# Filler matmuls on the Tensor engine before the second-half products after the last two layer norms that feed products

A Trainium2 kernel in raw Bass, reviewed for correctness before it was run.

## The reference

~~~python
import math
import jax, jax.numpy as jnp
from jax import lax
import numpy as np
D_MODEL = 1024
BATCH = 1
SEQ = 512
DEPTH = 4
DEC_BATCH = 8
DEC_SEQ = 8
PAST_LEN = 1024
PAGE_SIZE = 128
N_MIXERS = 3
N_GMLP_LAYERS = (DEPTH + 2) // 3
N_CONV_LAYERS = (DEPTH + 1) // 3
N_MLA_LAYERS = DEPTH // 3
ALPHA = (2.0 * DEPTH) ** 0.25
BETA = (8.0 * DEPTH) ** -0.25
LN_EPS = 1e-5
RMS_EPS = 1e-6
GMLP_DIM = 2 * D_MODEL
GMLP_GROUPS = 8
GMLP_CHUNK = 128
CONV_WIDTH = 31
MLA_HEADS = 8
MLA_Q_RANK = 384
MLA_KV_RANK = 256
MLA_NOPE = 128
MLA_ROPE = 64
MLA_V = 128
ROPE_THETA = 10000.0
Q_BLOCK = 128
MLA_SCALE = (MLA_NOPE + MLA_ROPE) ** -0.5
FFN_DIM = ((8 * D_MODEL + 3 * 256 - 1) // (3 * 256)) * 256
kernel_name = 'hybrid_gmlp_conformer_mla_adaln_deepnorm_step'
def layer_norm(x, g, b):
    xf = x.astype(jnp.float32)
    mu = jnp.mean(xf, -1, keepdims=True)
    var = jnp.mean(jnp.square(xf - mu), -1, keepdims=True)
    return ((xf - mu) * lax.rsqrt(var + LN_EPS)).astype(x.dtype) * g + b
def rms_norm(x, g):
    xf = x.astype(jnp.float32)
    return (xf * lax.rsqrt(jnp.mean(jnp.square(xf), -1, keepdims=True) + RMS_EPS)).astype(x.dtype) * g
def rope(x, pos):
    half = x.shape[-1] // 2
    inv = ROPE_THETA ** (-jnp.arange(half, dtype=jnp.float32) / half)
    ang = pos.astype(jnp.float32)[:, None] * inv[None, :]
    cos = jnp.cos(ang)[None, :, None, :].astype(x.dtype)
    sin = jnp.sin(ang)[None, :, None, :].astype(x.dtype)
    x1, x2 = x[..., :half], x[..., half:]
    return jnp.concatenate([x1 * cos - x2 * sin, x2 * cos + x1 * sin], -1)
def adaln(c, w, b):
    m = (jax.nn.silu(c) @ w + b).reshape(c.shape[0], 6, 1, D_MODEL)
    return m[:, 0], m[:, 1], m[:, 2], m[:, 3], m[:, 4], m[:, 5]
def swiglu_ffn(h, wg, wu, wd):
    return (jax.nn.silu(h @ wg) * (h @ wu)) @ wd
def gmlp_mixer(h, w_in, ln_g, ln_b, w_s, b_s, w_out):
    bsz, t, _ = h.shape
    z = jax.nn.gelu(h @ w_in, approximate=False)
    u, v = z[..., :GMLP_DIM], z[..., GMLP_DIM:]
    v = layer_norm(v, ln_g, ln_b)
    l = min(t, GMLP_CHUNK)
    n = t // l
    cg = GMLP_DIM // GMLP_GROUPS
    causal = jnp.tril(jnp.ones((l, l), dtype=bool))
    w = jnp.where(causal[None], w_s[:, :l, :l], 0)
    vc = v.reshape(bsz, n, l, GMLP_GROUPS, cg)
    mixed = jnp.einsum('gts,bnsgc->bntgc', w, vc) + b_s[:, :l].T[None, None, :, :, None]
    y = (u * mixed.reshape(bsz, t, GMLP_DIM)) @ w_out
    return y, v
def conv_module(h, ctx, w_pw1, b_pw1, w_dw, b_dw, ln_g, ln_b, w_pw2, b_pw2):
    a = h @ w_pw1 + b_pw1
    a = a[..., :D_MODEL] * jax.nn.sigmoid(a[..., D_MODEL:])
    full = jnp.concatenate([ctx, a], 1)
    y = lax.conv_general_dilated(full, w_dw[:, None, :], window_strides=(1,), padding='VALID',
                                 dimension_numbers=('NWC', 'WIO', 'NWC'),
                                 feature_group_count=D_MODEL) + b_dw
    y = jax.nn.silu(layer_norm(y, ln_g, ln_b))
    return y @ w_pw2 + b_pw2, full[:, -(CONV_WIDTH - 1):]
def mla_project(h, pos, w_down, g_q, g_kv, w_uq, w_uk):
    bsz, t, _ = h.shape
    d = h @ w_down
    q_lat = rms_norm(d[..., :MLA_Q_RANK], g_q)
    ckv = rms_norm(d[..., MLA_Q_RANK:MLA_Q_RANK + MLA_KV_RANK], g_kv)
    kr = rope(d[..., MLA_Q_RANK + MLA_KV_RANK:][:, :, None, :], pos)[:, :, 0]
    q = (q_lat @ w_uq).reshape(bsz, t, MLA_HEADS, MLA_NOPE + MLA_ROPE)
    q_abs = jnp.einsum('bthn,chn->bthc', q[..., :MLA_NOPE], w_uk)
    q_rope = rope(q[..., MLA_NOPE:], pos)
    return q_abs, q_rope, ckv, kr
def mla_out(ctx, w_uv, w_o):
    bsz, t = ctx.shape[:2]
    o = jnp.einsum('bthc,chv->bthv', ctx, w_uv).reshape(bsz, t, MLA_HEADS * MLA_V)
    return o @ w_o
def mla_prompt_attend(q_abs, q_rope, ckv, kr):
    bsz, t = q_abs.shape[:2]
    nb = t // Q_BLOCK
    qa = q_abs.reshape(bsz, nb, Q_BLOCK, MLA_HEADS, MLA_KV_RANK).swapaxes(0, 1)
    qr = q_rope.reshape(bsz, nb, Q_BLOCK, MLA_HEADS, MLA_ROPE).swapaxes(0, 1)
    key_pos = jnp.arange(t)
    def block(args):
        qa_b, qr_b, start = args
        s = (jnp.einsum('bqhc,bkc->bhqk', qa_b, ckv)
             + jnp.einsum('bqhr,bkr->bhqk', qr_b, kr)).astype(jnp.float32) * MLA_SCALE
        q_pos = start + jnp.arange(Q_BLOCK)
        s = jnp.where(key_pos[None, :] <= q_pos[:, None], s, -jnp.inf)
        p = jax.nn.softmax(s, -1).astype(ckv.dtype)
        return jnp.einsum('bhqk,bkc->bqhc', p, ckv)
    ctx = lax.map(block, (qa, qr, jnp.arange(nb) * Q_BLOCK))
    return ctx.swapaxes(0, 1).reshape(bsz, t, MLA_HEADS, MLA_KV_RANK)
def mla_sample_attend(q_abs, q_rope, ckv_new, kr_new, ckv_past, kr_past):
    t = q_abs.shape[1]
    p_len = ckv_past.shape[1]
    s_past = (jnp.einsum('bqhc,bkc->bhqk', q_abs, ckv_past)
              + jnp.einsum('bqhr,bkr->bhqk', q_rope, kr_past)).astype(jnp.float32) * MLA_SCALE
    s_new = (jnp.einsum('bqhc,bkc->bhqk', q_abs, ckv_new)
             + jnp.einsum('bqhr,bkr->bhqk', q_rope, kr_new)).astype(jnp.float32) * MLA_SCALE
    s_new = jnp.where(jnp.tril(jnp.ones((t, t), dtype=bool)), s_new, -jnp.inf)
    p = jax.nn.softmax(jnp.concatenate([s_past, s_new], -1), -1).astype(ckv_new.dtype)
    return (jnp.einsum('bhqk,bkc->bqhc', p[..., :p_len], ckv_past)
            + jnp.einsum('bhqk,bkc->bqhc', p[..., p_len:], ckv_new))
def setup_inputs(seed: int = 0) -> dict:
    key = jax.random.key(seed)
    ks = iter(jax.random.split(key, 48))
    f32 = jnp.float32
    def nrm(shape, scale):
        return jax.random.normal(next(ks), shape, f32) * scale
    def gain(shape):
        return 1.0 + nrm(shape, 0.01)
    n_pages = PAST_LEN // PAGE_SIZE
    n_pool = (DEC_BATCH * n_pages * 5) // 4
    d = D_MODEL
    inputs = {}
    inputs['x_prompt'] = nrm((BATCH, SEQ, d), 1.0)
    inputs['x_sample'] = nrm((DEC_BATCH, DEC_SEQ, d), 1.0)
    inputs['cache_ckv'] = nrm((N_MLA_LAYERS, n_pool, PAGE_SIZE, MLA_KV_RANK), 1.0)
    inputs['cache_krope'] = nrm((N_MLA_LAYERS, n_pool, PAGE_SIZE, MLA_ROPE), 1.0)
    inputs['state_conv'] = nrm((N_CONV_LAYERS, DEC_BATCH, CONV_WIDTH - 1, d), 0.5)
    perm = jax.random.permutation(next(ks), n_pool)[:DEC_BATCH * n_pages]
    inputs['page_table'] = perm.reshape(DEC_BATCH, n_pages).astype(jnp.int32)
    inputs['c_prompt'] = nrm((BATCH, d), 1.0)
    inputs['c_sample'] = nrm((DEC_BATCH, d), 1.0)
    inputs['ada_w'] = nrm((DEPTH, d, 6 * d), d ** -0.5)
    inputs['ada_b'] = nrm((DEPTH, 6 * d), 0.01)
    inputs['ln_mix_g'] = gain((DEPTH, d))
    inputs['ln_mix_b'] = nrm((DEPTH, d), 0.01)
    inputs['ln_ffn_g'] = gain((DEPTH, d))
    inputs['ln_ffn_b'] = nrm((DEPTH, d), 0.01)
    inputs['ffn_w_gate'] = nrm((DEPTH, d, FFN_DIM), d ** -0.5)
    inputs['ffn_w_up'] = nrm((DEPTH, d, FFN_DIM), d ** -0.5 * BETA)
    inputs['ffn_w_down'] = nrm((DEPTH, FFN_DIM, d), FFN_DIM ** -0.5 * BETA)
    inputs['gmlp_w_in'] = nrm((N_GMLP_LAYERS, d, 2 * GMLP_DIM), d ** -0.5)
    inputs['gmlp_ln_g'] = gain((N_GMLP_LAYERS, GMLP_DIM))
    inputs['gmlp_ln_b'] = nrm((N_GMLP_LAYERS, GMLP_DIM), 0.01)
    inputs['gmlp_w_s'] = nrm((N_GMLP_LAYERS, GMLP_GROUPS, GMLP_CHUNK, GMLP_CHUNK), GMLP_CHUNK ** -0.5)
    inputs['gmlp_b_s'] = 1.0 + nrm((N_GMLP_LAYERS, GMLP_GROUPS, GMLP_CHUNK), 0.1)
    inputs['gmlp_w_out'] = nrm((N_GMLP_LAYERS, GMLP_DIM, d), GMLP_DIM ** -0.5 * BETA)
    inputs['conv_w_pw1'] = nrm((N_CONV_LAYERS, d, 2 * d), d ** -0.5)
    inputs['conv_b_pw1'] = nrm((N_CONV_LAYERS, 2 * d), 0.01)
    inputs['conv_w_dw'] = nrm((N_CONV_LAYERS, CONV_WIDTH, d), CONV_WIDTH ** -0.5)
    inputs['conv_b_dw'] = nrm((N_CONV_LAYERS, d), 0.01)
    inputs['conv_ln_g'] = gain((N_CONV_LAYERS, d))
    inputs['conv_ln_b'] = nrm((N_CONV_LAYERS, d), 0.01)
    inputs['conv_w_pw2'] = nrm((N_CONV_LAYERS, d, d), d ** -0.5 * BETA)
    inputs['conv_b_pw2'] = nrm((N_CONV_LAYERS, d), 0.01)
    inputs['mla_w_down'] = nrm((N_MLA_LAYERS, d, MLA_Q_RANK + MLA_KV_RANK + MLA_ROPE), d ** -0.5)
    inputs['mla_g_q'] = gain((N_MLA_LAYERS, MLA_Q_RANK))
    inputs['mla_g_kv'] = gain((N_MLA_LAYERS, MLA_KV_RANK))
    inputs['mla_w_uq'] = nrm((N_MLA_LAYERS, MLA_Q_RANK, MLA_HEADS * (MLA_NOPE + MLA_ROPE)), MLA_Q_RANK ** -0.5)
    inputs['mla_w_uk'] = nrm((N_MLA_LAYERS, MLA_KV_RANK, MLA_HEADS, MLA_NOPE), MLA_KV_RANK ** -0.5)
    inputs['mla_w_uv'] = nrm((N_MLA_LAYERS, MLA_KV_RANK, MLA_HEADS, MLA_V), MLA_KV_RANK ** -0.5 * BETA)
    inputs['mla_w_o'] = nrm((N_MLA_LAYERS, MLA_HEADS * MLA_V, d), (MLA_HEADS * MLA_V) ** -0.5 * BETA)
    return inputs
def reference(x_prompt, x_sample, cache_ckv, cache_krope, state_conv, page_table, c_prompt, c_sample,
              ada_w, ada_b, ln_mix_g, ln_mix_b, ln_ffn_g, ln_ffn_b, ffn_w_gate, ffn_w_up, ffn_w_down,
              gmlp_w_in, gmlp_ln_g, gmlp_ln_b, gmlp_w_s, gmlp_b_s, gmlp_w_out,
              conv_w_pw1, conv_b_pw1, conv_w_dw, conv_b_dw, conv_ln_g, conv_ln_b, conv_w_pw2, conv_b_pw2,
              mla_w_down, mla_g_q, mla_g_kv, mla_w_uq, mla_w_uk, mla_w_uv, mla_w_o):
    dec_b = x_sample.shape[0]
    past_len = page_table.shape[1] * cache_ckv.shape[2]
    pos_p = jnp.arange(x_prompt.shape[1])
    pos_s = past_len + jnp.arange(x_sample.shape[1])
    xp, xs = x_prompt, x_sample
    ckv_p_rows, kr_p_rows, ckv_s_rows, kr_s_rows = [], [], [], []
    conv_p_states, conv_s_states, gmlp_v_rows = [], [], []
    for i in range(DEPTH):
        kind, j = i % N_MIXERS, i // N_MIXERS
        sh1p, sc1p, g1p, sh2p, sc2p, g2p = adaln(c_prompt, ada_w[i], ada_b[i])
        sh1s, sc1s, g1s, sh2s, sc2s, g2s = adaln(c_sample, ada_w[i], ada_b[i])
        hp = xp * (1 + sc1p) + sh1p
        hs = xs * (1 + sc1s) + sh1s
        if kind == 0:
            op, _ = gmlp_mixer(hp, gmlp_w_in[j], gmlp_ln_g[j], gmlp_ln_b[j], gmlp_w_s[j], gmlp_b_s[j], gmlp_w_out[j])
            os_, v_s = gmlp_mixer(hs, gmlp_w_in[j], gmlp_ln_g[j], gmlp_ln_b[j], gmlp_w_s[j], gmlp_b_s[j], gmlp_w_out[j])
            gmlp_v_rows.append(v_s)
        elif kind == 1:
            ctx0 = jnp.zeros((xp.shape[0], CONV_WIDTH - 1, D_MODEL), xp.dtype)
            op, st_p = conv_module(hp, ctx0, conv_w_pw1[j], conv_b_pw1[j], conv_w_dw[j], conv_b_dw[j],
                                   conv_ln_g[j], conv_ln_b[j], conv_w_pw2[j], conv_b_pw2[j])
            os_, st_s = conv_module(hs, state_conv[j], conv_w_pw1[j], conv_b_pw1[j], conv_w_dw[j], conv_b_dw[j],
                                    conv_ln_g[j], conv_ln_b[j], conv_w_pw2[j], conv_b_pw2[j])
            conv_p_states.append(st_p)
            conv_s_states.append(st_s)
        else:
            qa, qr, ckv, kr = mla_project(hp, pos_p, mla_w_down[j], mla_g_q[j], mla_g_kv[j], mla_w_uq[j], mla_w_uk[j])
            op = mla_out(mla_prompt_attend(qa, qr, ckv, kr), mla_w_uv[j], mla_w_o[j])
            ckv_p_rows.append(ckv)
            kr_p_rows.append(kr)
            qa, qr, ckv, kr = mla_project(hs, pos_s, mla_w_down[j], mla_g_q[j], mla_g_kv[j], mla_w_uq[j], mla_w_uk[j])
            ckv_past = cache_ckv[j, page_table].reshape(dec_b, past_len, MLA_KV_RANK)
            kr_past = cache_krope[j, page_table].reshape(dec_b, past_len, MLA_ROPE)
            os_ = mla_out(mla_sample_attend(qa, qr, ckv, kr, ckv_past, kr_past), mla_w_uv[j], mla_w_o[j])
            ckv_s_rows.append(ckv)
            kr_s_rows.append(kr)
        xp = layer_norm(ALPHA * xp + g1p * op, ln_mix_g[i], ln_mix_b[i])
        xs = layer_norm(ALPHA * xs + g1s * os_, ln_mix_g[i], ln_mix_b[i])
        fp = swiglu_ffn(xp * (1 + sc2p) + sh2p, ffn_w_gate[i], ffn_w_up[i], ffn_w_down[i])
        fs = swiglu_ffn(xs * (1 + sc2s) + sh2s, ffn_w_gate[i], ffn_w_up[i], ffn_w_down[i])
        xp = layer_norm(ALPHA * xp + g2p * fp, ln_ffn_g[i], ln_ffn_b[i])
        xs = layer_norm(ALPHA * xs + g2s * fs, ln_ffn_g[i], ln_ffn_b[i])
    return (xp, xs, jnp.stack(ckv_p_rows), jnp.stack(kr_p_rows), jnp.stack(ckv_s_rows), jnp.stack(kr_s_rows),
            jnp.stack(conv_p_states), jnp.stack(conv_s_states), jnp.stack(gmlp_v_rows))
_drawn_inputs = setup_inputs
def setup_inputs(seed=0):
    import zlib
    import numpy as np
    out = dict(_drawn_inputs(seed))
    spreads = {}
    factors = {'cache_ckv': 8.0,
     'cache_krope': 8.0,
     'ada_b': 4.386,
     'ln_mix_g': 2.873,
     'ln_mix_b': 2.814,
     'ln_ffn_g': 2.961,
     'ln_ffn_b': 2.891,
     'gmlp_ln_g': 20.635,
     'gmlp_ln_b': 21.553,
     'gmlp_b_s': 3.036,
     'conv_b_pw1': 6.842,
     'conv_b_dw': 8.0,
     'conv_ln_g': 45.522,
     'conv_ln_b': 37.802,
     'conv_b_pw2': 8.0,
     'mla_g_q': 8.0,
     'mla_g_kv': 18.168,
     'mla_w_uq': 8.0,
     'mla_w_uk': 8.0}
    for name, (base, spread) in spreads.items():
        noise = np.random.default_rng([zlib.crc32(name.encode()), seed]).standard_normal(out[name].shape)
        drawn = base * np.exp(spread * noise) if base else spread * noise
        out[name] = __import__('jax').numpy.asarray(drawn.astype(out[name].dtype))
    for name, factor in factors.items():
        out[name] = (out[name] * factor).astype(out[name].dtype)
    return out
~~~

## The kernel before

This version passed the check below.

Parts that the change does not touch are left out, as marked.

~~~python
from contextlib import ExitStack
import numpy as np
import concourse.bass as bass
from concourse import mybir
F32 = mybir.dt.float32
F32R = mybir.dt.float32r
I32 = mybir.dt.int32
ACT = mybir.ActivationFunctionType
ALU = mybir.AluOpType
AX = mybir.AxisListType
P = 128
D = 1024
KT = D // P
SEQ = 512
DEC_B, DEC_T = 8, 8
NS = DEC_B * DEC_T
TOK = SEQ + NS
HALF = TOK // 2
HP = SEQ - HALF
TT = 5
DEPTH = 4
NC = 1 + DEC_B
ADA_M = 6 * KT
FFN = 2816
GDIM = 2048
GROUPS = 8
CW = 31
CTX = CW - 1
QT, QC = 4, 32
TG = -(-CW // QT)
HEADS, NOPE, ROPE, VD = 8, 128, 64, 128
QR, KVR = 384, 256
DOWN = QR + KVR + ROPE
PAGES, PAGE = 8, 128
PAST = PAGES * PAGE
R = HEADS * DEC_T
ALPHA = (2.0 * DEPTH) ** 0.25
LN_EPS, RMS_EPS = 1e-5, 1e-6
SCALE = (NOPE + ROPE) ** -0.5
NEG = -1e30
UNIT = 1024
SLOTS, BANKS = 5, 4
CP, ADA_PAIRS = 32, 24
ADA0, ADA1 = 3, 5
ADA_V = (0, 3, 3, 2, 2, 2, 2, 2)
ADA_FIRST = 5
def ada_groups(l):
    last = 4 + (l % 3 == 0)
    return {5: 3, 9: 4, 13: 4, 17: last}, 8 - last
def ada_behind(l, m):
    return ada_groups(l)[0].get(m, 0) if l < DEPTH else 0
def ada_used_by(l, m):
    return ADA_FIRST + sum(n for t, n in ada_groups(l)[0].items() if t <= m)
RING_T = 4
SCORE_BANKS = (4, 5, 2, 3)
C_ADA, C_LN, C_PW1, C_DW, C_CG, C_CB, C_PW2, C_C = 0, 192, 320, 336, 344, 352, 360, 368
C_END = C_C + NC * KT
SAMPLES = CTX + SEQ + 2
FULL = SAMPLES + DEC_B * (CTX + DEC_T)
XW = SEQ + QT * (TG - 1)
class Tally:
    def __init__(self, start=0):
        self.n = start
    def up(self, k=1):
        self.n += k
        return self.n
N_SETUP = 14
OUTS, VOUTS = 3, 8
def token_parts(hi, lo, both, t):
    if t == TT - 1:
        return (lambda k: both[:, k, :],)
    cols = slice(t * P, (t + 1) * P)
    return lambda k: hi[:, k, cols], lambda k: lo[:, k, cols]
def token_tile(t):
    return slice(TOK - P, TOK) if t == TT - 1 else slice(t * P, (t + 1) * P)
def half_cols(h):
    return slice(h * HALF, (h + 1) * HALF)
def trunk(nc, A, O):
    ctx = ExitStack()
    with ctx:
        def sem(name):
            return ctx.enter_context(nc.semaphore(name))
        top = [-(-nc.sbuf_base // 64) * 64]
        def at(name, shape, dt, offset):
            return nc.alloc_sbuf_tensor_at(name, shape, dt, offset=offset)
        def size(shape):
            n = 4
            for s in shape[1:]:
                n *= s
            return -(-n // 64) * 64
        def sb(name, shape, dt=F32):
            t = at(name, shape, dt, top[0])
            top[0] += size(shape)
            return t
        def region(nbytes):
            start = top[0]
            top[0] += nbytes
            return start
        class Place:
            def __init__(self, start, nbytes, tag):
                self.at, self.end, self.tag = start, start + nbytes, tag
            def __call__(self, name, shape, dt=F32):
                t = at(name, shape, dt, self.at)
                self.at += size(shape)
                assert self.at <= self.end, (self.tag, name, self.at - self.end)
                return t
        ident = sb("ident", [P, P])
        ones = sb("ones", [P, P])
        xa = sb("xa", [P, KT, TOK])
        par = sb("par", [P, C_END])
        cs = sb("cs", [P, RING_T, KT, NC])
        cb = sb("cb", [P, RING_T, KT, NC])
        ag = sb("ag", [P, 2 * DEPTH + 1, KT])
        ab = sb("ab", [P, 2 * DEPTH + 1, KT])
        gate = sb("gate", [P, RING_T, KT, NC])
        cact = sb("cact", [P, KT, CP])
        mtmp = sb("mtmp", [P, KT, NC])
        ada_row_at = region(size([P, TOK]))
        ada_row = at("ada_row", [P, 512], F32, ada_row_at)
        epsl = sb("epsl", [P, 2])
        pt_sb = sb("pt_sb", [1, DEC_B * PAGES], I32)
        w_hi_at = top[0]
        w_hi = sb("w_hi", [P, SLOTS, UNIT], F32R)
        w_lo = sb("w_lo", [P, SLOTS, UNIT], F32R)
        w_raw = at("w_raw", [P, SLOTS, UNIT], F32, top[0] - size([P, SLOTS, UNIT]))
        HB = 2 * KT * TOK * 4
        h_at = region(HB)
        h_hi = at("h_hi", [P, KT, TOK], F32R, h_at)
        h_lo = at("h_lo", [P, KT, TOK], F32R, h_at + HB // 2)
        a_at = region(HB)
        a_hi = at("a_hi", [P, KT, TOK], F32R, a_at)
        a_lo = at("a_lo", [P, KT, TOK], F32R, a_at + HB // 2)
        LNB = 4 * TOK * 8
        ln_at = region(LNB)
        lp = Place(ln_at, LNB, "ln")
        part = lp("part", [P, 2, 2, TOK])
        s_sum = at("s_sum", [P, TOK], F32, ln_at)
        mean = at("mean", [P, TOK], F32, ln_at + TOK * 4)
        s_sq = at("s_sq", [P, TOK], F32, ln_at + 2 * TOK * 4)
        rstd = at("rstd", [P, TOK], F32, ln_at + 3 * TOK * 4)
        sqt = lp("sqt", [P, 2, HALF])
        lp("sqt2", [P, 2, HALF])
        sqy = at("sqy", [P, 2, TOK], F32, ln_at + 4 * TOK * 4)
        sg = lp("sg", [P, 2, HALF])
        pr = lp("pr", [P, 2, HALF])
        sq = at("sq", [P, KT, TOK], F32, h_at + HB // 2)
        s_at = top[0]
        SB = nc.sbuf_usable_end - s_at
        HFB = 2 * 4 * HALF * 4
        hf_at = s_at + (SB - HFB) // 64 * 64
        hf = at("hf", [P, 2, 4, HALF], F32, hf_at)
        sp0 = Place(s_at, SB, "setup")
        x_in = sp0("x_in", [P, TT, D])
        stage = sp0("stage", [P, 4, P])
        ada_first = [sp0(f"ada_first{i}", [P, 2048]) for i in range(3)]
        ada_first += [at(f"ada_first{i}", [P, 2048], F32, ln_at + (i - 3) * 8192) for i in (3, 4)]
        sp1 = Place(s_at, SB, "gmlp")
        v_sb = sp1("v_sb", [P, TT, GDIM])
        wsT = sp1("wsT", [P, GROUPS, P])
        wssT = sp1("wssT", [P, GROUPS, NS])
        bag = sp1("bag", [P, TT, 2])
        vrs = sp1("vrs", [P, TT])
        vnb = sp1("vnb", [P, TT])
        gl = Place(ln_at, LNB, "gmlp-ln")
        vn = gl("vn", [P, 2, TT, 256])
        u_sb = (gl("u_sb0", [P, TOK]), at("u_sb1", [P, TOK], F32, ada_row_at))
# ... lines 167 to 258 left out
        pb = ctx.enter_context(nc.psum_tensor("pb", [P, 8, 512], F32))
# ... lines 260 to 377 left out
        GU = ((0, 6), (6, 8), (14, 8))
        DCH = ((0, 256), (256, 256), (512, 192))
# ... lines 380 to 429 left out
        def plan_conv(l):
            j = l // 3
            for m in range(KT):
# ... lines 433 to 442 left out
                plan.mark[l, m] = len(plan.srcs)
            plan_down_norm(A["conv_w_pw2"][j], 0, KT, by_half=True)
        def plan_mla(l):
            j = l // 3
# ... lines 447 to 463 left out
            plan.product(5 * DEC_B + 1)
            plan_down_norm(A["mla_w_o"][j], 0, KT, by_half=True)
        def plan_ffn(l):
            wg, wu, wd = A["ffn_w_gate"][l], A["ffn_w_up"][l], A["ffn_w_down"][l]
# ... lines 468 to 491 left out
        N_UNITS = len(plan.srcs)
# ... lines 493 to 498 left out
        turn_at = []
        stat_banks = {}
        tail_banks = {}
        def tail_rows(tt):
# ... lines 503 to 525 left out
        def _(sp):
            for dst, src in loads[0::2]:
                sp.dma_start(dst, src).then_inc(const_in, 16)
            U = Tally()
# ... lines 530 to 542 left out
            AP = Tally(KT)
# ... lines 544 to 654 left out
        def _(pool):
# ... lines 656 to 666 left out
            U = Tally()
# ... lines 668 to 715 left out
        def _(pe):
            U, G, X, AR, PR, AT, AB = [Tally() for _ in range(7)]
# ... lines 718 to 724 left out
            HI, LO = Tally(), Tally()
# ... lines 726 to 729 left out
            def wait_lo(s):
                if unit_in[s] >= LO.n:
                    LO.up(unit_in[s] + 1 - LO.n)
                    pe.wait_ge(split_lo, LO.n)
            def mm(out, lhsT, rhs, start, stop):
                return nc.tensor.matmul(out, lhsT, rhs, start=start, stop=stop)
            def ada_pair(p, first, end):
# ... lines 737 to 747 left out
                for q in range(4):
                    last = mm(pb[CP * q:CP * (q + 1), AB.n, :], cact[:, k, :],
                              buf[:, q * 512:(q + 1) * 512], first, end)
                last.then_inc(ada_used, 1)
            def ada_turn():
                pe.wait_ge(ada_copied, AT.up())
                transposes([(i * P, ada_row[:, i * P:(i + 1) * P]) for i in range(4)])
            def ada_pairs(n, part_ends=False):
                for i in range(n):
                    if PR.n % KT == 0 and AT.n < PR.n // KT:
                        ada_turn()
                    ada_pair(PR.n, PR.n % KT == 0, PR.n % KT == KT - 1 or (part_ends and i == n - 1))
                    PR.up()
            def ada_rest(l):
                n = ada_groups(l)[1]
                for i in range(n):
                    ada_pair(PR.n, i == 0, i == n - 1)
                    PR.up()
            def acc_bank():
                pe.wait_ge(acc_free, G.n + 1)
                return G.n % BANKS
            def aux_bank():
                pe.wait_ge(aux_free, X.n + 1)
                return BANKS + X.n % BANKS
            def product(out, ks, w_at, parts, w_moves=False):
                return part_product(out, ks, w_at, parts, True, True, w_moves)
            def part_product(out, ks, w_at, parts, first, end, w_moves=False):
                for q, k in enumerate(ks):
                    s, cols = w_at(k)
                    wait_hi(s)
                    for e, part_at in enumerate(parts):
                        a = part_at(k)
                        lhsT, rhs = (a, w_hi[:, s, cols]) if w_moves else (w_hi[:, s, cols], a)
                        mm(out, lhsT, rhs, first and q == 0 and e == 0, False)
                for q, k in enumerate(ks):
                    s, cols = w_at(k)
                    wait_lo(s)
                    a = parts[0](k)
                    lhsT, rhs = (a, w_lo[:, s, cols]) if w_moves else (w_lo[:, s, cols], a)
                    last = mm(out, lhsT, rhs, False, end and q == len(ks) - 1)
                return last
            def half_product(slot, kt, h, act, waits=None, a_waits=None):
                b = acc_bank()
                hi, lo = act
                if waits is not None or a_waits is not None:
                    for k in range(0, kt, 4):
                        if a_waits is None:
                            pe.wait_ge(h_ready, 4 * waits + 2 * h + k // 4 + 1)
                        else:
                            pe.wait_ge(a_ready, 8 + a_waits + 8 * h + k + 4)
                        last = part_product(pb[:, b, 0:HALF], range(k, min(k + 4, kt)),
                                            lambda k: (slot, slice(k * P, (k + 1) * P)),
                                            (lambda k: hi[:, k, half_cols(h)], lambda k: lo[:, k, half_cols(h)]),
                                            k == 0, k + 4 >= kt)
                else:
                    last = product(pb[:, b, 0:HALF], range(kt), lambda k: (slot, slice(k * P, (k + 1) * P)),
                                   (lambda k: hi[:, k, half_cols(h)], lambda k: lo[:, k, half_cols(h)]))
                last.then_inc(acc_ready, 1)
                G.up()
            def transposes(parts):
                b = aux_bank()
                for n, (c0, src) in enumerate(parts):
                    rows, cols = src.shape
                    last = nc.tensor.transpose(pb[0:cols, b, c0:c0 + rows], src, ident[0:rows, 0:rows])
                last.then_inc(aux_ready, 1)
                X.up()
            def late_products(kt, late):
                slots = take_units(2)
                for k0, k1 in ((0, kt - late), (kt - late, kt)):
                    pe.wait_ge(a_ready, 8 + AR.n - 2 * (kt - k1))
                    for i in range(4):
                        if k0 == 0:
                            pe.wait_ge(acc_free, G.n + i + 1)
                        last = part_product(pb[:, (G.n + i) % BANKS, 0:HALF], range(k0, k1),
                                            lambda k: (slots[i // 2], slice(k * P, (k + 1) * P)),
                                            (lambda k: a_hi[:, k, half_cols(i % 2)],
                                             lambda k: a_lo[:, k, half_cols(i % 2)]), k0 == 0, k1 == kt)
                        if k0:
                            last.then_inc(acc_ready, 1)
                G.up(4)
                return slots
            def down(kt, late=0):
                if late:
                    late_products(kt, late)
                for m in range(2 if late else 0, KT):
                    (s,) = take_units(1)
                    for h in range(2):
                        pe.wait_ge(a_ready, 8 + AR.n - 1 + h)
                        half_product(s, kt, h, (a_hi, a_lo))
            PT, YR, SQ, NT, both_n = Tally(), Tally(), Tally(), Tally(1), Tally()
            def two_banks(t, h):
                banks = []
                for _ in range(2):
                    banks.append(aux_bank())
                    X.up()
                stat_banks[t, h] = banks
                return [pb[:, b, 0:HALF] for b in banks]
            def second_stats():
                mean_p, sq_p = two_banks(NT.n, 1)
                cols = half_cols(1)
                pe.wait_ge(part_ready, PT.n + 2)
                mm(mean_p, ones[:], part[:, 0, 0, cols], True, False)
                mm(sq_p, ones[:], part[:, 1, 0, cols], True, False)
                pe.wait_ge(part_ready, PT.n + 4)
                mm(mean_p, ones[:], part[:, 0, 1, cols], False, True).then_inc(mean_ready, 1)
                mm(sq_p, ones[:], part[:, 1, 1, cols], False, True).then_inc(aux_ready, 1)
                PT.up(4)
                YR.up(5)
                SQ.up(7)
                NT.up()
            def first_four(t, h, step, units=None):
                parts = 4 if h else 2
                kn = KT // parts
                for part_ in range(parts):
                    if h and part_ % 2 == 0:
                        pe.wait_ge(h_pair, 2 * t + part_ // 2 + 1)
                    else:
                        pe.wait_ge(h_ready, 4 * t + 2 * h + (part_ // 2 if h else part_) + 1)
                    for i in range(4):
                        if part_ == 0:
                            if units is not None and i % 2 == 0:
                                units(i // 2)
                            pe.wait_ge(acc_free, G.n + i + 1)
                        last = step(i, range(kn * part_, kn * part_ + kn), (G.n + i) % BANKS)
                        if part_ == parts - 1:
                            last.then_inc(acc_ready, 1)
                            if t and h == 0 and i == 0:
                                second_stats()
                G.up(4)
            def first_halves(t, h, slots):
                def step(i, ks, b):
                    return part_product(pb[:, b, 0:HALF], ks, lambda k: (slots[i], slice(k * P, (k + 1) * P)),
                                        (lambda k: h_hi[:, k, half_cols(h)], lambda k: h_lo[:, k, half_cols(h)]),
                                        0 in ks, KT - 1 in ks)
                first_four(t, h, step, None if h else lambda _: slots.extend(take_units(2)))
            def first_tokens(t, h, slots, widths, both):
                def step(i, ks, b):
                    blk, tt = ((0, 2), (0, 3), (0, 4), (1, 2))[i] if h else divmod(i, 2)
                    n = widths[blk]
                    if tt == TT - 1:
                        if KT - 1 not in ks:
                            return None
                        pe.wait_ge(both_ready, both_n.up())
                        ks = range(KT)
                    return part_product(pb[:, b, 0:n], ks,
                                        lambda k: (slots[blk][k // 4], slice(k % 4 * n, (k % 4 + 1) * n)),
                                        token_parts(h_hi, h_lo, both, tt), 0 in ks, KT - 1 in ks, w_moves=True)
                def units(blk):
                    slots[blk] = take_units(2)
                first_four(t, h, step, None if h else units)
            def conv_stats(h):
                mean_p, sq_p = two_banks("conv", h)
                cols = half_cols(h)
                pe.wait_ge(q_done, KT - 1)
                mm(mean_p, ones[:], s_sum[:, cols], True, False)
                mm(sq_p, ones[:], s_sq[:, cols], True, False)
                pe.wait_ge(yc_ready, KT)
                mm(mean_p, ones[:], yc[:, KT - 1, cols], False, True).then_inc(mean_ready, 1)
                pe.wait_ge(ysq_ready, KT)
                mm(sq_p, ones[:], sqy[:, (KT - 1) % 2, cols], False, True).then_inc(aux_ready, 1)
            def down_norm(kt, by_half=False, late=0, between=None, early=()):
                slots = list(early)
                if by_half and between is None:
                    for part_ in range(4):
                        pe.wait_ge(a_ready, 8 + AR.n - 16 + 2 * part_ + 2)
                        for i in range(4):
                            if part_ == 0:
                                slots += take_units(1)
                                pe.wait_ge(acc_free, G.n + i + 1)
                            last = part_product(pb[:, (G.n + i) % BANKS, 0:HALF], range(2 * part_, 2 * part_ + 2),
                                                lambda k: (slots[i], slice(k * P, (k + 1) * P)),
                                                (lambda k: a_hi[:, k, 0:HALF], lambda k: a_lo[:, k, 0:HALF]),
                                                part_ == 0, part_ == 3)
                            if part_ == 3:
                                last.then_inc(acc_ready, 1)
                    G.up(4)
                if late:
                    slots = late_products(kt, late)
                for m in range(len(slots), 4):
                    slots += take_units(1)
                    if by_half:
                        if between is not None:
                            between(m)
                        half_product(slots[m], kt, 0, (a_hi, a_lo), a_waits=AR.n - 16)
                        continue
                    for h in range(2):
                        pe.wait_ge(a_ready, 8 + AR.n - 1 + h)
                        half_product(slots[m], kt, h, (a_hi, a_lo))
                if by_half:
                    for s in slots:
                        half_product(s, kt, 1, (a_hi, a_lo), a_waits=AR.n - 16)
                slots = []
                for m in range(4):
                    slots += take_units(1)
                    half_product(slots[m], kt, 0, (a_hi, a_lo))
                mean_p, sq_p = two_banks(NT.n, 0)
                cols = half_cols(0)
                pe.wait_ge(part_ready, PT.n + 1)
                mm(mean_p, ones[:], part[:, 0, 0, cols], True, False)
                mm(sq_p, ones[:], part[:, 1, 0, cols], True, False)
                b = acc_bank()
                for k0, k1 in ((0, kt // 2), (kt // 2, kt)):
                    last = part_product(pb[:, b, 0:HALF], range(k0, k1),
                                        lambda k: (slots[0], slice(k * P, (k + 1) * P)),
                                        (lambda k: a_hi[:, k, half_cols(1)], lambda k: a_lo[:, k, half_cols(1)]),
                                        k0 == 0, k1 == kt)
                    if k0 == 0:
                        pe.wait_ge(part_ready, PT.n + 3)
                        mm(mean_p, ones[:], part[:, 0, 1, cols], False, False)
                        pe.wait_ge(y_ready, YR.n + 4)
                        mm(mean_p, ones[:], xa[:, 7, cols], False, True).then_inc(mean_ready, 1)
                        mm(sq_p, ones[:], part[:, 1, 1, cols], False, False)
                        pe.wait_ge(sq_ready, SQ.n + 4)
                        mm(sq_p, ones[:], sq[:, 7, cols], False, True).then_inc(aux_ready, 1)
                last.then_inc(acc_ready, 1)
                G.up()
                for m in range(1, 4):
                    half_product(slots[m], kt, 1, (a_hi, a_lo))
            def turn_out(tt, q, ms, starts=True):
                rows = tail_rows(tt)
                if starts:
                    tail_banks[tt, q] = aux_bank()
                    X.up()
                for m in ms:
# ... lines 972 to 974 left out
            def down_last(kt):
# ... lines 976 to 1003 left out
                for tt in range(2, TT):
                    turn_out(tt, 1, (7,), False).then_inc(yt_ready, 1)
                tail_banks["spare"] = BANKS + X.n % BANKS
            def gate_up(first, count, l, fresh):
                wait_h, more = 2 * l + 1, l + 1 < DEPTH
# ... lines 1009 to 1013 left out
                for m in range(2 * fresh, count):
                    s_a, s_b = take_units(2)
                    for h in range(2):
                        for s in (s_a, s_b):
                            half_product(s, KT, h, (h_hi, h_lo))
                    ada_pairs(ada_behind(l + 1, first + m), first + m == max(ada_groups(l)[0]))
            pe.wait_ge(const_in, 16 * N_SETUP)
# ... lines 1021 to 1042 left out
            def gmlp(l):
# ... lines 1044 to 1051 left out
                for n, (gg, tt) in enumerate(first_order(GROUPS)):
# ... lines 1053 to 1059 left out
                    product(pb[:, b, 0:256], range(KT),
                            lambda k: (slots[gg][k // 4], slice(k % 4 * 256, k % 4 * 256 + 256)),
                            token_parts(h_hi, h_lo, h_both_v, tt), w_moves=True).then_inc(acc_ready, 1)
                    G.up()
                    if l == 0 and tt == TT - 1:
# ... lines 1065 to 1069 left out
                def gated_u(i):
                    (s,) = take_units(1)
                    for h in range(2):
                        half_product(s, KT, h, (h_hi, h_lo))
                def spatial(i):
                    g, mt = divmod(i, 2)
                    pe.wait_ge(vn_ready, VN.n + g + 1)
                    b = aux_bank()
                    for tt in range(4):
                        last = mm(pb[:, b, tt * P:(tt + 1) * P], vn[:, g % 2, tt, mt * P:(mt + 1) * P],
                                  one(wsT, g), True, True)
                    last.then_inc(aux_ready, 1)
                    X.up()
                    b = aux_bank()
                    mm(pb[:, b, 0:NS], vn[:, g % 2, 4, mt * P:(mt + 1) * P], one(wssT, g),
                       True, True).then_inc(aux_ready, 1)
                    X.up()
                for ph in range(2):
# ... lines 1088 to 1097 left out
            VN = Tally()
            def conv(l):
# ... lines 1100 to 1112 left out
                for m in range(KT):
                    if m < KT - 2:
                        s_a, s_b = take_units(2)
                        for h in range(2):
                            for s in (s_a, s_b):
                                half_product(s, KT, h, (h_hi, h_lo))
                    pe.wait_ge(diag_ready, m + 1)
                    pe.wait_ge(x4_full[m % 2], 16 * QT * (m // 2 + 1))
                    b = aux_bank()
                    for g in range(TG):
                        for q in range(QT):
                            last = mm(pb[QC * q:QC * (q + 1), b, :], diag[:, m % 2, q, g, :],
                                      x4[:, m % 2, q, QT * g:QT * g + SEQ], g == 0, g == TG - 1)
                    last.then_inc(aux_ready, 1)
# ... lines 1127 to 1136 left out
                AR.up(16)
                down_norm(KT, by_half=True)
            def tok_major(chunk, kts, parts):
                slots, slot_of, n = chunk
                b = acc_bank()
                product(pb[:, b, 0:n], range(kts),
                        lambda k: (slots[slot_of(k)[0]], slice(slot_of(k)[1] * n, (slot_of(k)[1] + 1) * n)),
                        parts, w_moves=True).then_inc(acc_ready, 1)
                G.up()
            def mla(l):
# ... lines 1147 to 1164 left out
                for i, (c, tt) in enumerate(first_order(len(DCH))):
# ... lines 1166 to 1171 left out
                    tok_major((slots[c], lambda k: (k // 4, k % 4), DCH[c][1]), KT,
                              token_parts(h_hi, h_lo, h_both_d, tt))
                pe.wait_ge(aux_free, X.n + BANKS)
                pe.wait_ge(ql_scaled, 1)
# ... lines 1176 to 1194 left out
                def absorb(h):
                    pe.wait_ge(acc_free, BANKS + nope_done[h])
                    b = acc_bank()
                    for c in range(2):
                        last = mm(pb[:, b, c * NS:(c + 1) * NS], ukT[:, h, c * P:(c + 1) * P], qn[:, h, SEQ:],
                                  True, True)
                    last.then_inc(acc_ready, 1)
                    G.up()
                expand_at.append(X.n)
                def expand(b, lhs, rhs):
                    for c in range(2):
                        last = mm(pb[:, b, :], lhs(c), rhs(c), c == 0, c == 1)
                    last.then_inc(kvt_ready, 1)
                nope_done = {}
# ... lines 1209 to 1231 left out
                def scores(i):
# ... lines 1233 to 1236 left out
                    for n in (2 * i, 2 * i + 1):
                        mm(pb[:, SCORE_BANKS[n % 4], 0:N], qn[:, n % HEADS, q], kn[:, n % HEADS, 0:N], True, False)
                    for n in (2 * i, 2 * i + 1):
                        r = slice(n % 2 * ROPE, (n % 2 + 1) * ROPE)
                        mm(pb[:, SCORE_BANKS[n % 4], 0:N], qrT[r, n % HEADS // 2, q], krT[r, 0:N], False, True
                           ).then_inc(sc_ready, 1)
                def turn_rows(n):
# ... lines 1244 to 1250 left out
                def contexts(n):
# ... lines 1252 to 1254 left out
                    for kb in range(qb + 1):
                        last = mm(pb[:, n % 2, 0:P], vtok[:, kb, h * P:(h + 1) * P], pT[:, n % 2, kb, :],
                                  kb == 0, kb == qb)
                    last.then_inc(acc_ready, 1)
                    G.up()
                NA = 4 * HEADS
# ... lines 1261 to 1296 left out
                def sample_scores(p):
                    pe.wait_ge(acc_free, G.n + BANKS)
                    score_banks[p] = []
                    for q in range(3):
# ... lines 1301 to 1303 left out
                        for c in range(2):
                            for n in range(2):
                                k = pgT[:, n, c, k0:k1] if q < 2 else ckvT[:, c, k0:k1]
                                mm(pair_rows(b, n, k1 - k0), qas[:, c, 2 * p + n].rearrange("p h t -> p (h t)"), k,
                                   c == 0, False)
                        for n in range(2):
                            rows = slice(ROPE * n, ROPE * (n + 1))
                            k = pgrT[rows, k0:k1] if q < 2 else krT[rows, k0:k1]
                            last = mm(pair_rows(b, n, k1 - k0), qrs[rows, p].rearrange("p h t -> p (h t)"), k,
                                      False, True)
                        last.then_inc(aux_ready, 1)
                        X.up()
                def turn_context():
                    transposes([(c * P, scx[:, c * P:(c + 1) * P]) for c in range(2)])
                PAIRS = DEC_B // 2
                turn_pages(0)
                for p in range(PAIRS):
# ... lines 1321 to 1335 left out
                    for g in range(PAGES + 1):
                        for n in range(2):
                            last = mm(pair_rows(b, n, KVR), spT[:, g, R * n:R * (n + 1)],
                                      pgs[p % 3][:, n, g, :] if g < PAGES else ckv[:, 4, :], g == 0, g == PAGES)
                    last.then_inc(aux_ready, 1)
                    X.up()
                    context = X.n + BANKS
                def last_samples(m):
# ... lines 1344 to 1346 left out
                    elif m == 2:
# ... lines 1348 to 1350 left out
                        for h in range(HEADS):
                            for c in range(2):
                                last = mm(pb[:, b, h * NS:(h + 1) * NS], uv[:, c, h * P:(h + 1) * P], ctxs[:, c, h, :],
                                          c == 0, c == 1)
                        last.then_inc(acc_ready, 1)
                        G.up()
                AR.up(16)
                down_norm(KT, by_half=True, between=last_samples, early=early)
            for l in range(DEPTH):
                (gmlp, conv, mla)[l % 3](l)
# ... lines 1361 to 1370 left out
        def _(act):
            fn = nc.scalar.activation
            G, Q, SV, VNA, KA, LA = Tally(), Tally(), Tally(), Tally(), Tally(), Tally()
# ... lines 1374 to 1385 left out
            YR, MN = Tally(), Tally()
# ... lines 1387 to 1395 left out
            def deviation(t, h):
                b_mean, b_sq = stat_banks[t, h]
                act.wait_ge(mean_ready, MN.up())
                fn(sqt[:, h, :], pb[:, b_mean, 0:HALF], ACT.Square).then_inc(sq_ready, 1)
                act.wait_ge(var_ready, SV.up())
                fn(pb[:, b_sq, 0:HALF], pb[:, b_sq, 0:HALF], ACT.Sqrt, bias=epsl[:, 0:1]).then_inc(std_ready, 1)
            def apply(t, early, loads=None):
                for h in range(2):
# ... lines 1404 to 1408 left out
                    for g in range(2):
# ... lines 1410 to 1412 left out
                        for i in range(4):
                            m = 4 * g + i
                            if m % 2 == 0:
                                act.wait_ge(n_ready, 8 * t + 4 * h + m // 2 + 1)
                            for dst in (hf[:, g, i, 0:w], h_hi[:, m, h * HALF:h * HALF + w]):
                                last = fn(dst, xa[:, m, h * HALF:h * HALF + w], ACT.Identity,
                                          scale=cs[:, t % RING_T, m, 0:1], bias=cb[:, t % RING_T, m, 0:1])
# ... lines 1420 to 1433 left out
            def final():
# ... lines 1435 to 1455 left out
                for tt in range(2, TT):
                    rows = tail_rows(tt)
                    standard(yt[:, tt, 0:512] if tt < TT - 1 else pb[0:rows, tail_banks["spare"], :],
                             rows, tt, slice(0, 512))
            def gate(q, b, func, **kw):
# ... lines 1461 to 1604 left out
            def mla(l):
# ... lines 1606 to 1648 left out
                NA = 4 * HEADS
                def expo(n):
                    N = (n // HEADS + 1) * P
# ... lines 1652 to 1663 left out
                for n in range(NA):
                    N = (n // HEADS + 1) * P
# ... lines 1666 to 1707 left out
        def _(dve):
            v = nc.vector
            G, X, XR, SG = Tally(), Tally(), Tally(), Tally()
            ST, SQ, LA, GB = Tally(), Tally(), Tally(), [Tally(), Tally()]
# ... lines 1712 to 1746 left out
            AC, PR = Tally(), Tally()
# ... lines 1748 to 1807 left out
            SQ, HF = Tally(), Tally()
# ... lines 1809 to 1861 left out
            def first_half(g):
                dve.wait_ge(hf_ready, HF.up())
                ms = slice(4 * g, 4 * g + 4)
                v.tensor_tensor(h_lo[:, ms, half_cols(0)], hf[:, g], h_hi[:, ms, half_cols(0)].bitcast(F32),
                                ALU.subtract).then_inc(h_ready, 1)
            def second_half(p):
                dve.wait_ge(hf_ready, HF.up())
                ms, src = slice(2 * p, 2 * p + 2), hf[:, p // 2, 2 * (p % 2):2 * (p % 2) + 2, :]
                v.tensor_copy(h_hi[:, ms, SEQ:], src[:, :, HP:])
                dve.drain()
                v.tensor_tensor(h_lo[:, ms, half_cols(1)], src, h_hi[:, ms, half_cols(1)].bitcast(F32),
                                ALU.subtract).then_inc(h_ready if p % 2 else h_pair, 1)
            def down_norm(e, early=None, by_half=False, between=None):
# ... lines 1875 to 1925 left out
            def down_last(e):
# ... lines 1927 to 1981 left out
                dve.wait_ge(xh_ready, 5)
                ps = pb[0:NS, tail_banks["spare"], :]
                v.tensor_tensor(ps, ps, fgb[0:NS, 0, 0:512], ALU.mult)
                dve.drain()
# ... lines 1986 to 2031 left out
            def sample_pairs(both):
                dve.drain()
                v.tensor_copy(both[:, :, 0:NS], h_lo[:, :, SEQ:])
                v.tensor_copy(both[:, :, NS:], h_hi[:, :, SEQ:]).then_inc(both_ready, 1)
            def gmlp(l):
                j = l // 3
# ... lines 2038 to 2116 left out
            VV, VO = Tally(), Tally()
# ... lines 2118 to 2133 left out
            def conv(l):
# ... lines 2135 to 2212 left out
                dve.wait_ge(bias_in, 1)
                down_norm(2 * l, ffn_first, by_half=True)
            def down_tokens(c, tt):
                c0, n = DCH[c]
# ... lines 2217 to 2229 left out
            def mla(l):
# ... lines 2231 to 2342 left out
                NA = 4 * HEADS
# ... lines 2344 to 2354 left out
                def scale_rows(n):
                    N = (n // HEADS + 1) * P
# ... lines 2357 to 2397 left out
                PAIRS = DEC_B // 2
# ... lines 2399 to 2433 left out
                dve.wait_ge(kv_out, 64)
                down_norm(2 * l, ffn_first, by_half=True, between=sample_values)
            for t in range(1, 2 * DEPTH):
                l, n = divmod(t, 2)
# ... lines 2438 to 2462 left out
INS = ["x_prompt", "x_sample", "cache_ckv", "cache_krope", "state_conv", "page_table", "c_prompt", "c_sample",
# ... lines 2464 to 2467 left out
OUTS_ = {
# ... lines 2469 to 2494 left out
def kernel(**inputs):
# ... lines 2496 to 2500 left out
    for name, a in arrays.items():
        feeds["in_" + name] = a
        A[name] = nc.dram_tensor("in_" + name, a.shape, mybir.dt.from_np(a.dtype), kind="ExternalInput").ap()
    for name, shape in OUTS_.items():
        O[name] = nc.dram_tensor("out_" + name, shape, F32, kind="ExternalOutput").ap()
# ... lines 2506 to 2509 left out
~~~

## The change

After a layer norm, the Tensor engine runs the first four products on the first half of the tokens, then waits while the second half is normalised and split. In the last layer little or no adaLN work is left to fill that wait, so the array idles and its clock can fall back. The change issues 24 matmuls at norm 6 and 36 at norm 7 on operands that are already resident. Their results go to the columns past `HALF` of a statistics bank, which no one reads, so the array stays busy until the second half arrives.

~~~diff
--- before.py
+++ after.py
@@ -52,8 +52,9 @@
 def ada_used_by(l, m):
     return ADA_FIRST + sum(n for t, n in ada_groups(l)[0].items() if t <= m)
 RING_T = 4
 SCORE_BANKS = (4, 5, 2, 3)
+UNREAD = {6: 24, 7: 36}
 C_ADA, C_LN, C_PW1, C_DW, C_CG, C_CB, C_PW2, C_C = 0, 192, 320, 336, 344, 352, 360, 368
 C_END = C_C + NC * KT
 SAMPLES = CTX + SEQ + 2
 FULL = SAMPLES + DEC_B * (CTX + DEC_T)
@@ -857,8 +858,12 @@
                 NT.up()
             def first_four(t, h, step, units=None):
                 parts = 4 if h else 2
                 kn = KT // parts
+                if h:
+                    spare = stat_banks[t, 1][0] if t else None
+                    for _ in range(UNREAD.get(t, 0)):
+                        mm(pb[:, spare, HALF:], h_hi[:, 0, 0:P], h_hi[:, 1, 0:512 - HALF], True, True)
                 for part_ in range(parts):
                     if h and part_ % 2 == 0:
                         pe.wait_ge(h_pair, 2 * t + part_ // 2 + 1)
                     else:
~~~

## The check

The check is the build for the chip, then a run in the instruction-level simulator with its race detector on. The run must end, and the outputs must be finite and agree with the reference within bounds. The ways it can end:

A. it passes
B. a data race: two accesses to the same memory (SBUF, PSUM or DRAM) that nothing orders, a PSUM bank conflict among them
C. a semaphore race: a wait that different increments can meet, or an increment or clear that is not ordered with a wait and can change what the wait sees
D. deadlock or hang: instructions wait on each other for ever, whether the build finds the cycle, the simulator stops, or the run times out
E. NaN or inf turns up in an output or on the way
F. wrong values: finite, but they differ from the reference by more than the check allows
G. a read of memory that was never written or still holds another tile's data, or an access out of bounds
H. the build refuses the kernel: no space, an operand or instruction that the hardware rules do not allow, or a check of the builder such as low-precision accumulation
I. the chip stops the program with an error

## The review, before the run

**What is added.** In `first_four`, when `h` is 1, the PE issues `mm(pb[:, spare, HALF:], h_hi[:, 0, 0:P], h_hi[:, 1, 0:512 - HALF], True, True)`. It does so 24 times for t=6 and 36 times for t=7. `spare` is `stat_banks[t, 1][0]`, the bank that holds the mean of the second half. The matmuls carry no semaphore and stand before the first `pe.wait_ge(h_pair, ...)`.

**Shapes and limits: safe.** HALF is 288, so the output is [128, 224] fp32 at columns 288..511 and stays inside one 2 KiB bank. The stationary operand is 128x128 and the moving operand 128x224, both F32R like the existing products. Moving widths of 192 already occur through `DCH`.

**Key lookup: safe.** `NT` starts at 1 and `second_stats` runs once in each `first_four(t, 0)` with t > 0. `stat_banks[6, 1]` and `stat_banks[7, 1]` therefore exist when read. At t=0 `spare` is None and the count is 0.

**Operands: safe.** `h_hi[:, 0:2]` in columns 0..223 belongs to the first half. The PE waited for that half with `h_ready` in `first_four(t, 0)`. Later rewrites of `h_hi` should sit behind completions of later PE work, which follows the filler in PE order.

**Accumulation bits: safe.** The mean group closed with `mm(mean_p, ..., False, True)` before the filler. `start=True` clears only bits, over a bank with no open group. The sum of squares is in another bank. The filler values are finite and unread.

**Semaphore counts: safe.** No increment or wait is added and no tally moves, so the old pairing of counts is intact and no new cycle can form.

**Bank ownership: the doubtful place.** `second_stats` runs inside `first_four(t, 0)`, in the last part at `i == 0`. It ends the mean group with `.then_inc(mean_ready, 1)`. From there ACT may start `fn(sqt[:, h, :], pb[:, b_mean, 0:HALF], ACT.Square)`. The vector side, whose norm code is not shown, must also use the mean before it can raise `n_ready`, and it later releases the bank through `aux_free`.

On the PE, three steps of the last part follow `second_stats`: 3 x 4 k-tiles x 3 products = 36 matmuls. Their `acc_free` waits were taken in part 0. At t=7 their weight slots were already awaited there too, so `wait_hi` and `wait_lo` add nothing.

For t=7 `more` is false, so there should be no adaLN work in between, and the filler comes next. No wait lies between the mean matmul and the filler that would show that ACT or DVE has finished with the bank. The first wait on the second half's normalisation is `h_pair`, which comes after the filler. At t=6 any leftover adaLN pairs would wait on weight arrivals, but not on readers of this mean.

So PE writes into `pb[:, b_mean, 288:512]` are unordered against the ACT read of `pb[:, b_mean, 0:288]`, and against any vector reads of it, on all 128 partitions. The bytes are disjoint, but the bank and the quadrants are the same. The Trainium skill's PSUM page says that a TensorE write and another engine's access in one bank and quadrant collide even at disjoint columns, and that guarding must be by bank. The 36 matmuls in between give some delay, but a delay is not an order. The filler is also meant to run while the second half is being normalised, which is when this bank is in use.

A safe form would first wait on `aux_free` for this bank, or use a bank whose release the PE has already observed.

**Least trust:** the choice of `stat_banks[t, 1][0]` with no wait on its readers. A pass would need the detector to compare PSUM by bytes only, or to judge by simulated time with the mean already consumed.

Chances: A 22, B 70, C 1, D 1, E 1, F 2, G 1, H 1, I 1.

Forecast: B

## The result

The version failed with a data race.

~~~text
PsumBankConflict: PSUM bank conflict (core 0): PE WRITE(pb) and the earlier DVE READ(pb) both use PSUM bank 5, partitions 0-31, and nothing orders them: the earlier instruction is DVE instruction #1978 and engine PE is only synchronized with DVE instructions through #1974. Two engines may not access one 2048-byte PSUM bank within the same 32-partition quadrant at the same time, reads included and whether or not their bytes overlap (here partitions 0-127 on DVE and 0-127 on PE): the bank is one single-ported RAM per partition and the hardware does not arbitrate. On trn2 the NEFF runs to completion and NRT reports TRAINIUM_NC_ERROR_TYPE_PSUM_COLLISION (NRT_EXEC_COMPLETED_WITH_ERR, code 1004), a colliding read can return corrupted data and a colliding Activation or DVE write is mostly dropped; measured for every pairing of a PE write, an Activation read or write and a DVE read or write in one block, clean across quadrants and across banks. Order the two with a semaphore wait, or put them on different banks. (neuron-cc's scheduler fences such pairs, in a pass concourse does not run; Tile serializes the accesses to each PSUM bank.)
Prior Instruction I-34736 : DVE TensorTensor out=[dt.float32@xa_51_set+288:[[4608, 128], [576, 2], [1, 288]]] in=[dt.float32@xa_51_set+288:[[4608, 128], [576, 2], [1, 288]], dt.float32@pb_set+2560:[[4096, 128], [0, 2], [1, 288]]] op=AluOpType.subtract 
Current Instruction I-22069 :  PE Matmult out=[dt.float32@pb_set+2848:[[4096, 128], [1, 224]]] in=[dt.float32r@h_hi_66_set+576:[[4608, 128], [1, 224]], dt.float32r@h_hi_66_set:[[4608, 128], [1, 128]]] start_tensor_calc=True stop_tensor_calc=True tile_size=(128, 128) tile_position=(0, 0) 
~~~

## The repair

A later version passed the same check. Against the failing version:

~~~diff
--- before.py
+++ after.py
@@ -47,19 +47,19 @@
 def ada_groups(l):
     last = 4 + (l % 3 == 0)
     return {5: 3, 9: 4, 13: 4, 17: last}, 8 - last
 def ada_behind(l, m):
     return ada_groups(l)[0].get(m, 0) if l < DEPTH else 0
 def ada_used_by(l, m):
     return ADA_FIRST + sum(n for t, n in ada_groups(l)[0].items() if t <= m)
 RING_T = 4
 SCORE_BANKS = (4, 5, 2, 3)
-UNREAD = {6: 24, 7: 36}
+UNREAD = {6: 22, 7: 32}
 C_ADA, C_LN, C_PW1, C_DW, C_CG, C_CB, C_PW2, C_C = 0, 192, 320, 336, 344, 352, 360, 368
 C_END = C_C + NC * KT
 SAMPLES = CTX + SEQ + 2
 FULL = SAMPLES + DEC_B * (CTX + DEC_T)
 XW = SEQ + QT * (TG - 1)
 class Tally:
     def __init__(self, start=0):
         self.n = start
     def up(self, k=1):
@@ -854,21 +854,20 @@
                 mm(sq_p, ones[:], part[:, 1, 1, cols], False, True).then_inc(aux_ready, 1)
                 PT.up(4)
                 YR.up(5)
                 SQ.up(7)
                 NT.up()
             def first_four(t, h, step, units=None):
                 parts = 4 if h else 2
                 kn = KT // parts
                 if h:
-                    spare = stat_banks[t, 1][0] if t else None
                     for _ in range(UNREAD.get(t, 0)):
-                        mm(pb[:, spare, HALF:], h_hi[:, 0, 0:P], h_hi[:, 1, 0:512 - HALF], True, True)
+                        mm(pb[:, aux_bank(), 0:256], h_hi[:, 0, 0:P], h_hi[:, 1, 0:256], True, True)
                 for part_ in range(parts):
                     if h and part_ % 2 == 0:
                         pe.wait_ge(h_pair, 2 * t + part_ // 2 + 1)
                     else:
                         pe.wait_ge(h_ready, 4 * t + 2 * h + (part_ // 2 if h else part_) + 1)
                     for i in range(4):
                         if part_ == 0:
                             if units is not None and i % 2 == 0:
                                 units(i // 2)
~~~

## Which parts matter

Each of these was run through the same check:

- only the part of the repair at lines 56 to 56 (from `UNREAD = {6: 24, 7: 36}`) of the failing version: failed with a data race, as before
- only the part of the repair at lines 863 to 865 (from `spare = stat_banks[t, 1][0] if t else None`) of the failing version: passed the check

## Why

**The fault.** `second_stats` takes two banks with `two_banks(NT.n, 1)` and closes the mean of the second token half with `mm(mean_p, ones[:], part[:, 0, 1, cols], False, True).then_inc(mean_ready, 1)`. From that increment the bank belongs to its readers. ACT squares the mean from `pb[:, b_mean, 0:HALF]`, and DVE subtracts it from the activations.

The change then fetches the same bank with `spare = stat_banks[t, 1][0] if t else None` and writes `pb[:, spare, HALF:]` with no wait. The first wait tied to second-half progress, `h_pair`, stands after the filler. The PE therefore has nothing that tells it the readers have finished.

**How the message follows.** The DVE operand is `pb_set+2560`. With 512 columns per bank, 5 x 512 = 2560, so it is bank 5 from column 0, 288 wide, with a step of 0 over two rows. That is one mean broadcast over two feature rows.

Its other operand, `xa_51_set+288` with a step of 576, is rows 0 and 1 of `xa` at columns 288..575. This is the first pair of the second half.

The PE output is `pb_set+2848`, and 2560 + 288 = 2848: bank 5, columns 288..511, 224 wide. Its inputs match `h_hi[:, 0, 0:P]` and `h_hi[:, 1, 0:224]`, so this is a filler matmul.

The PE had observed DVE only through #1974, and the subtract is #1978. The columns are disjoint, but both accesses use bank 5 on partitions 0-127. The checker judges by bank and quadrant.

**What the repair does.** The write becomes `mm(pb[:, aux_bank(), 0:256], ...)`, and the `spare` line goes. `aux_bank` executes `pe.wait_ge(aux_free, X.n + 1)` and returns `BANKS + X.n % BANKS`, the next bank in the rotation.

The PE now waits for that bank's previous user to release it before it writes. If no other aux bank is taken in between, that user is the first half's mean, four uses back. First-half products have already waited for that half's normalised data.

The filler does not call `X.up()`, so every filler of one burst uses the same bank. The next real user waits for the same count and is also a PE instruction, so it follows the filler in PE order. Nothing reads the filler values. This is a real order between the engines, so it cures the fault and does not merely silence the check.

**Which lines matter.** The runs of parts decide this. Lines 863 to 865 alone, with the counts still 24 and 36, passed. The new counts `UNREAD = {6: 22, 7: 32}` alone failed with a data race. The lower counts are neither needed nor enough to pass.

The change from 224 to 256 columns sits in the same part as the new bank, so no run separates them. By the bank rule in the message the width cannot matter, since any column of bank 5 would conflict. Keeping the old width in the guarded bank was not run.

**Not settled.** The message does not say whether the norm was 6 or 7. It names only the DVE subtract; the ACT read of the same bank had no visible order against the filler either, but no run reports it. The lines that increment `aux_free` are left out above, so the matching of releases to banks rests on the passing run.

## On a chip

It can do harm on a chip if the two accesses overlap in time. The Trainium skill's PSUM page reports collisions measured for a TensorE write with a VectorE read in one bank and quadrant, at disjoint columns too: the run ends with status 1004 and the reader mostly gets wrong data, which here would be the mean being subtracted. Whether they overlap on silicon in this kernel is not shown.

## The review in hindsight

The review named the cause and the letter. The deciding step was following the bank rather than the columns: "No wait lies between the mean matmul and the filler that would show that ACT or DVE has finished with the bank." It then placed `h_pair` after the filler and applied the rule by bank and quadrant, so disjoint columns were not accepted as a defence. It also treated the 36 matmuls in between as a delay and not an order.

It led with the ACT square as the conflicting read, because that line is printed, and added "any vector reads". The tool reported the vector subtract. That code is left out above, so this is no fault of the review.

The second remedy it offered, a bank whose release the PE has already observed, is close to the repair, which takes the next bank of the rotation behind an `aux_free` wait.

## What to carry to other kernels

When matmuls are added whose results nobody reads, treat the output as a real write: find who else uses that PSUM bank at that moment and which wait orders them. Unused columns of a bank that another engine is reading are not free space, because PSUM must be guarded by bank and 32-partition quadrant. Take the bank through the kernel's own allocator and its release wait, and check that the wait covers every earlier user of that bank; here that part of the repair, with its change of width, passed alone, while issuing fewer matmuls into the unguarded bank still failed.
